# A change to a kernel

A Trainium2 kernel in raw Bass. Each change is traced through the code before it is run; then its result is given, and at the end why.

## The inputs

From the reference program:

~~~python
D_MODEL = 1024
BATCH = 1
SEQ = 256
DEPTH = 1
SSD_EXPAND = 2
SSD_D_INNER = SSD_EXPAND * D_MODEL
SSD_HEAD_DIM = 64
SSD_HEADS = SSD_D_INNER // SSD_HEAD_DIM
SSD_GROUPS = 4
SSD_HEADS_PER_GROUP = SSD_HEADS // SSD_GROUPS
SSD_STATE = 128
SSD_CONV = 4
SSD_CHUNK = 128
SSD_CONV_CH = SSD_D_INNER + 2 * SSD_GROUPS * SSD_STATE
SSD_DT_MIN = 0.001
SSD_DT_MAX = 0.1
DA_HEAD_DIM = 64
DA_HEADS = D_MODEL // (2 * DA_HEAD_DIM)
DA_V_DIM = 2 * DA_HEAD_DIM
DA_WIDTH = DA_HEADS * 2 * DA_HEAD_DIM
Q_BLOCK = 128
N_BRANCH = 2
D_FF = 2816
EPS = 1e-6
IN_SIZES = [SSD_D_INNER, SSD_CONV_CH, SSD_HEADS, DA_WIDTH, DA_WIDTH, DA_WIDTH, N_BRANCH * D_MODEL]
D_IN_PROJ = sum(IN_SIZES)
IN_SPLITS = np.cumsum(IN_SIZES)[:-1].tolist()
ROPE_THETA = 10000.0
BLOCK = 128
HEAD_DIM = 64
SWA_HEADS = 8
SWA_KV_HEADS = 2
SWA_GROUP = SWA_HEADS // SWA_KV_HEADS
WINDOW = 128
MLA_HEADS = 8
MLA_NOPE_DIM = 64
MLA_ROPE_DIM = 32
MLA_V_DIM = 64
MLA_QK_DIM = MLA_NOPE_DIM + MLA_ROPE_DIM
def setup_inputs(seed=0):
    out = dict(first_inputs(seed))
    for name, value in second_inputs(seed + 1).items():
        if name != "x":
            out[name + "_2"] = value
    return out
def setup_inputs(seed=0):
    import zlib
    import numpy as np
    out = dict(_drawn_inputs(seed))
    spreads = {}
    factors = {'gate_b': 8.0,
     'ssd_conv_b': 3.617,
     'ffn2_post_g': 3.24,
     'mix_norm_g_2': 8.0,
     'swa_sinks_2': 61.656,
     'q_norm_g_2': 8.0,
     'kv_norm_g_2': 8.0,
     'ffn_norm_g_2': 5.275,
     'final_norm_g_2': 8.237}
    for name, (base, spread) in spreads.items():
        noise = np.random.default_rng([zlib.crc32(name.encode()), seed]).standard_normal(out[name].shape)
        drawn = base * np.exp(spread * noise) if base else spread * noise
        out[name] = __import__('jax').numpy.asarray(drawn.astype(out[name].dtype))
    for name, factor in factors.items():
        out[name] = (out[name] * factor).astype(out[name].dtype)
    return out
~~~

## The kernel

This version passes the check below. Parts that the changes do not touch are left out, as marked.

~~~python
import math
from contextlib import ExitStack
import numpy as np
import concourse.bass as bass
from concourse import mybir
ALU = mybir.AluOpType
ACT = mybir.ActivationFunctionType
AX = mybir.AxisListType
F32 = mybir.dt.float32
F32R = mybir.dt.float32r
BF16 = mybir.dt.bfloat16
P = 128
D = 1024
KD = D // P
NT = 2
# ... lines 16 to 31 left out
RING = 5
UNIT = 2048
# ... lines 34 to 63 left out
U_END = U_FFN3 + len(FF)
# ... lines 65 to 94 left out
    m for m, (k, _, h) in enumerate(XZ) if k == "z" and h == 0)})
# ... lines 96 to 110 left out
N_COLS = _n
ROW = dict(dt_bias=0, a_log=32, skip=64, sinks=96)
N_ROWS = ROW["sinks"] + SWA_HEADS
def tables():
# ... lines 115 to 118 left out
    cols = dict(
# ... lines 120 to 124 left out
    for name, dim in (("a", HD), ("b", ROPE)):
        inv = np.float32(10000.0) ** (-np.arange(0, dim, 2, dtype=np.float32) / np.float32(dim))
        ang = (np.arange(TOK, dtype=np.float32)[:, None] * inv[None, :].astype(np.float32)).astype(np.float32)
        for f, fn in (("cos", np.cos), ("sin", np.sin)):
            t = fn(ang.astype(np.float64)).astype(np.float32)
            cols[f"{f}_{name}"] = t.reshape(NT, P, dim // 2).transpose(1, 0, 2).reshape(P, -1)
    at, n = {}, 0
    for k, v in cols.items():
        at[k] = (n, n + v.shape[1])
        n += v.shape[1]
    return np.concatenate([np.asarray(v, np.float32) for v in cols.values()], 1), at, n
TABLES, T_AT, N_TABLES = tables()
LAST = [slice(0, 384), slice(384, 768), slice(768, 1024)]
# ... lines 138 to 140 left out
        self.eng, self.sem, self.n = eng, sem, 0
# ... lines 142 to 150 left out
def program(nc, w, out):
    with ExitStack() as ctx:
        def sb(name, shape, dt=F32):
            return ctx.enter_context(nc.sbuf_tensor(name, shape, dt))
        def sem(name):
            return ctx.enter_context(nc.semaphore(name))
        WL = sb("WL", [P, RING, UNIT], F32R)
        RAW = nc.alloc_sbuf_tensor_at("RAW", [P, RING, UNIT], F32, offset=nc.sbuf_base - 4 * RING * UNIT)
        WH = sb("WH", [P, RING, UNIT], F32R)
        H = sb("H", [P, NT, D])
        XN = sb("XN", [P, NT, D])
        XT = sb("XT", [P, KD, 2, TOK], F32R)
# ... lines 163 to 172 left out
        COLS = sb("COLS", [P, N_COLS])
# ... lines 174 to 183 left out
        ACC = ctx.enter_context(nc.psum_tensor("ACC", [P, 4, 512], F32))
        PS = [ACC[:, i, :] for i in range(4)]
# ... lines 186 to 189 left out
        SUBLN = COLS[:, GC["subln"]:GC["subln"] + 1]
# ... lines 191 to 221 left out
            n = 10 * (q % 3)
            return [SM[:, n + 2 * k:n + 2 * k + 2] for k in range(5)]
        GPRE = SCR[:, 2048:3072]
        BC = XN[:].rearrange("p t c -> p (t c)")
        SQT = GAIN[:, 0:1024].rearrange("p (j t) -> p j t", j=4)
# ... lines 227 to 238 stand in the diff
        gain_loaded, gpre_loaded, tile_half = map(sem, ("gain_loaded", "pre_gain_loaded", "first_tile_of_pair"))
        chunk_half = sem("chunk_half")
        act_steps, dve_steps, pool_steps = sem("act_steps"), sem("dve_steps"), sem("pool_steps")
        rstd_ok, xn_ok, xn_turned, xt_hi, xt_lo = map(sem, ("rstd_ok", "xn_ok", "xn_turned", "xt_hi", "xt_lo"))
        ident_loaded = sem("ident_loaded")
# ... lines 244 to 281 left out
        def half_of(n):
            return slice((n % 2) * 512, (n % 2 + 1) * 512)
        def beside(r):
            return 2 if r in (2, 4, 6, 8) else 1
        def score_bank(q):
            return 7 if q < SWA_HEADS and q % 2 else 4
        def g2_bank(n, t):
            return (2, 0, 2, 0)[n] + t
# ... lines 290 to 296 stand in the diff
            return ((4, 0), (4, 5), (6, 7), (4, 5))[n][t]
        def in2_bank(n, t):
            return ((4, 5), (0, 1), (4, 5))[n][t]
        def z_bank(n, t):
# ... lines 301 to 309 left out
        def _(sp):
            def load(c, src, wide, at=0, total=None):
# ... lines 312 to 314 left out
                if c >= RING:
                    sp.wait_ge(w_used, c - RING + 1)
                sp.dma_start(RAW[:, s, 0:rows * total].rearrange("p (k c) -> p k c", c=total)[:, :, at:at + wide],
                             src.rearrange("(k p) c -> p k c", p=P)).then_inc(raw[s], 16)
            def half_load(c, h, src, ranges):
                at, total = 0, sum(n for _, n in ranges)
# ... lines 321 to 326 left out
            def ffn_loads(u0, gate, up, down):
                for n, (kind, j) in enumerate(FF):
# ... lines 329 to 336 left out
                    if u0 == U_FFN1 and n == 6:
                        sp.dma_start(TAB[:, P:], w["tables"][:, P:]).then_inc(tab_loaded, 16)
                        sp.dma_start(COLS[:, KD:], w["cols"][:, KD:]).then_inc(loaded, 16)
                        sp.dma_start(ROWS[:], w["rows"].partition_broadcast(P)).then_inc(loaded, 16)
# ... lines 341 to 347 left out
                for j in range(n):
                    load(u0 + j, src[256 * j:256 * (j + 1), :], D)
            x_in, x_out = (a.rearrange("o (t p) d -> p (o t) d", p=P) for a in (w["x"], out))
            sp.dma_start(H[:, 0, 0:512], x_in[:, 0, 0:512]).then_inc(x_loaded[0][0], 16)
# ... lines 352 to 358 stand in the diff
                    sp.dma_start(part[:, :, n * 256:(n + 1) * 256],
                                 src[512 + 256 * h:768 + 256 * h, 0:256].rearrange("(k p) c -> p k c", p=P)
                                 ).then_inc(second_loaded[h], 16)
            ffn_loads(U_FFN1, w["ffn1_w_gate"], w["ffn1_w_up"], w["ffn1_w_down"])
# ... lines 363 to 387 left out
            sp.wait_ge(out_ok, 1)
            sp.dma_start(x_out[:, 0, :], XN[:, 0, :]).then_inc(stored, 16)
            sp.wait_ge(out_ok, 2)
            sp.dma_start(x_out[:, 1, BY_ACT:], XN[:, 1, BY_ACT:]).then_inc(stored, 16)
            sp.wait_ge(stored, 48)
        @block.scalar
        def _(act):
            own = Steps(act, act_steps)
            splits = iter(range(U_END))
            def split_hi():
                c = next(splits, None)
# ... lines 399 to 402 left out
                nc.scalar.activation(WH[:, s, 0:n], RAW[:, s, 0:n], ACT.Copy).then_inc(w_hi, 1)
# ... lines 404 to 410 left out
            def h_rstd(n, t):
                if n:
                    act.wait_ge(h_done, NT * (n - 1) + t + 1)
                else:
                    for part in x_loaded[t]:
                        act.wait_ge(part, 16)
                own.wait() if own.n else None
                junk = JUNK if n in (0, 2, 4) else XN[:, t, :]
                own.link(nc.scalar.activation(junk, H[:, t, :], ACT.Square, accum_out=SS[:, t:t + 1]))
                own.link(nc.scalar.activation(RS[:, t:t + 1], SS[:, t:t + 1], ACT.Ln, scale=1.0 / D, bias=EPS))
                nc.scalar.activation(RS[:, t:t + 1], RS[:, t:t + 1], ACT.Exp, scale=-0.5).then_inc(rstd_ok, 1)
            def xn_hi(n, t):
                for q in range(2):
                    act.wait_ge(xn_turned, 4 * n + 2 * t + q + 1)
                    nc.scalar.activation(XTH[:, 4 * q:4 * q + 4, t * P:(t + 1) * P],
                                         PS[6 + q][:].rearrange("p (k c) -> p k c", k=4), ACT.Copy).then_inc(xt_hi, 1)
            def chunk_tile(a, b, t):
                act.wait_ge(w_used, b + 1) if t else act.wait_ge(chunk_half, CHUNK[a] + 1)
            def ffn(f, u0):
                n0 = FF_STEPS * f
                def low_parts(j, n):
# ... lines 432 to 434 left out
                    bank = 2 - 2 * n
                    nc.scalar.activation(LOW[n], TOP[:, bank:bank + 2, TOK:2 * TOK], ACT.Copy).then_inc(low_kept, 1)
# ... lines 437 to 439 left out
                def hidden_hi(j):
                    act.wait_ge(hidden_ok, (FF_STEPS - 1) * f + j)
                    if j == FF_STEPS - 1:
                        nc.scalar.activation(LASTH, US.rearrange("p (k c) -> p k c", k=4), ACT.Copy).then_inc(hT_hi, 1)
                    else:
                        nc.scalar.activation(KTH[:, half_of(j)], US, ACT.Copy).then_inc(hT_hi, 1)
# ... lines 446 to 453 left out
                nc.scalar.activation(KTH[:, half_of(0)], PS[3], ACT.Copy).then_inc(hT_hi, 1)
# ... lines 455 to 509 left out
            def kt_hi(n, prev_unit, scale=1.0):
                act.wait_ge(k_turned, n + 1)
                act.wait_ge(w_used, prev_unit)
                nc.scalar.activation(KTH[:, half_of(n)], PS[7][:], ACT.Copy, scale=scale).then_inc(k_hi, 1)
# ... lines 514 to 526 left out
                        split_hi()
                    elif j == 3:
                        split_hi()
            def x_hi(t, q):
                act.wait_ge(xn_turned, 2 * q + t + 1)
# ... lines 532 to 569 stand in the diff
            split_hi()
            nc.scalar.preload_act_table(ACT.Silu)
            ffn(0, U_FFN1)
            boundary(0, U_FFN1 + len(FF) - 1, True)
            def z_silu(n, a, b):
# ... lines 575 to 577 left out
            for m, (kind, n, h) in enumerate(XZ):
                c = U_XZ + m
                if kind == "x":
                    if n == 6:
                        act.wait_ge(cums, 1)
                        nc.scalar.activation(CUMT[:], PS[3][0:2 * SSD_HEADS, P:2 * P], ACT.Copy).then_inc(cum_kept, 1)
# ... lines 584 to 586 left out
                    for f in range(2):
                        j = 2 * n + f
                        tap = GC["conv_w"] + 3 * XBC_TILES + j
                        ins = nc.scalar.activation(CONV[:, f * TOK:(f + 1) * TOK],
                                                   PS[n % 2][:, f * TOK:(f + 1) * TOK], ACT.Identity,
                                                   scale=COLS[:, tap:tap + 1],
                                                   bias=COLS[:, GC["conv_b"] + j:GC["conv_b"] + j + 1])
# ... lines 594 to 609 left out
                else:
                    split_hi()
                    act.wait_ge(w_used, c + 1)
                    nc.scalar.activation(DT_LOW, PS[7][0:SSD_HEADS, TOK:2 * TOK], ACT.Copy).then_inc(dt_low, 1)
# ... lines 614 to 624 left out
            def qkv(u):
                n = u - U_QKV
                split_hi()
                if n == 13:
                    for t in range(NT):
                        chunk_tile(U_GATE0, U_GATE0 + 1, t)
                        nc.scalar.activation(BUF1[:, t, 0:512], PS[gate_bank(0, t)][:], ACT.Copy).then_inc(gate0_kept, 1)
                elif n == 12:
                    pass
                elif n < 8:
                    act.wait_ge(w_used, u + 1)
                    nc.scalar.activation(QK[:, 2 * (n % 4):2 * (n % 4) + 2, n // 4, :],
                                         PS[q_bank(n)][:].rearrange("p (f t) -> p f t", f=2),
                                         ACT.Copy).then_inc(qkv_kept, 1)
                elif n % 2:
                    for t in range(NT):
                        chunk_tile(u - 1, u, t)
                        nc.scalar.activation(V[:, t, (n - 9) * 256:(n - 7) * 256], PS[v_bank(n // 2 - 4, t)][:],
                                             ACT.Copy).then_inc(qkv_kept, 1)
            qkv(U_QKV)
            u = U_QKV + 1
            for r in range(9):
# ... lines 647 to 655 left out
                if r:
                    n = r - 1
                    if n % 2 == 0:
                        act.wait_ge(ssd_st, n + 1)
                        nc.scalar.activation(STATE, PS[6][:], ACT.Copy).then_inc(state_ok, 1)
# ... lines 661 to 669 left out
            for h in range(9):
                if h:
                    act.wait_ge(p_turned, h)
                    nc.scalar.activation(PT, PS[6][:, 0:384], ACT.Copy).then_inc(p_kept, 1)
                if h < 8:
# ... lines 675 to 679 left out
                    for m in range(2):
                        for i, ks in enumerate((slice(0, P), slice(P, 3 * P))):
# ... lines 682 to 717 left out
            def heads_hi(p):
# ... lines 719 to 723 left out
                nc.scalar.activation(KTH[:, (p % 4) * TOK:(p % 4 + 1) * TOK], PS[6][:, 0:TOK], ACT.Copy).then_inc(o2_hi, 1)
# ... lines 725 to 730 left out
            def uq_keep(n):
                act.wait_ge(w_used, U_UQ + n + 1)
                for t in range(NT):
                    nc.scalar.activation(QM[:, t, 4 * n:4 * n + 4, :].rearrange("p h c -> p (h c)"),
                                         PS[2 - 2 * n + t][:, 0:384], ACT.Copy).then_inc(q_kept, 1)
            def swa_keep(r):
                act.wait_ge(swa_turned, r + 1)
                dst = GAIN[:, r * 512:(r + 1) * 512]
                nc.scalar.activation(dst, PS[(6, 7, 6)[r]][:], ACT.Copy).then_inc(swa_kept, 1)
# ... lines 740 to 744 left out
            def kv_keep(t):
                act.wait_ge(w_used, U_UKV + 1) if t else act.wait_ge(kv_half, 1)
                for h in range(2):
                    nc.scalar.activation(V[:, t, h * 512:(h + 1) * 512], PS[2 * t + h][:], ACT.Copy).then_inc(kv_kept, 1)
            for q in range(6):
                if q % 2:
                    for t in range(NT):
                        chunk_tile(U_IN2 + q - 1, U_IN2 + q, t)
                        nc.scalar.activation(PROJ[:, t, q // 2 * 512:q // 2 * 512 + IN2_W[q // 2]],
                                             PS[in2_bank(q // 2, t)][:, 0:IN2_W[q // 2]], ACT.Copy).then_inc(proj_kept, 1)
# ... lines 755 to 791 left out
            def mla_keep(r):
                act.wait_ge(mla_turned, r + 1)
                nc.scalar.activation(QK[0:MLA_QK, r, :, :], PS[7][0:MLA_QK, :].rearrange("p (a t) -> p a t", a=2),
                                     ACT.Copy).then_inc(mla_kept, 1)
            for q in range(18):
# ... lines 797 to 822 left out
                if 1 <= q <= 16:
# ... lines 824 to 826 left out
                    nc.scalar.activation(PT2[(q - 1) % 2], PS[5][:, 0:384], ACT.Copy).then_inc(p2_kept, 1)
# ... lines 828 to 833 left out
            for p, a in enumerate(LAST):
                act.wait_ge(last_half, p + 1)
                own.wait()
                own.link(nc.scalar.activation(JUNK[:, a], H[:, 1, a], ACT.Square, accum_out=SS[:, 1 + p:2 + p]))
# ... lines 838 to 844 left out
            nc.scalar.activation(XN[:, 1, 0:BY_ACT], XN[:, 1, 0:BY_ACT], ACT.Copy, scale=RS[:, 1:2]).then_inc(out_act, 1)
            act.wait_ge(out_act, 1)
            act.dma_start(out.rearrange("o (t p) d -> p (o t) d", p=P)[:, 1, 0:BY_ACT],
                          XN[:, 1, 0:BY_ACT]).then_inc(stored, 16)
        @block.gpsimd
        def _(pool):
            def gain(name, n=1):
# ... lines 852 to 857 stand in the diff
            pool.wait_ge(h_done, NT)
            gain("ssd_norm_g", 2)
            pool.dma_start(XDT[:, 0:256], w["lam"].partition_broadcast(P)).then_inc(lam_loaded, 16)
            pool.wait_ge(loaded, 32)
# ... lines 862 to 915 left out
        def _(dve):
            own = Steps(dve, dve_steps)
            tt, ts, stt = nc.vector.tensor_tensor, nc.vector.tensor_scalar, nc.vector.scalar_tensor_tensor
            splits = iter(range(U_END))
            def split_lo():
                c = next(splits, None)
# ... lines 922 to 924 left out
                dve.wait_ge(w_hi, c + 1)
                tt(WL[:, s, 0:n], RAW[:, s, 0:n], WH[:, s, 0:n].bitcast(F32), ALU.subtract).then_inc(w_lo, 1)
            def split_beside(m):
                c = next(splits)
                dve.wait_ge(w_hi, c + 1)
                for h in range(2):
                    a = slice(h * UNIT // 2, (h + 1) * UNIT // 2)
                    if U_IN2 + 2 == c:
                        a = slice(h * WIDTH[c] // 2, (h + 1) * WIDTH[c] // 2)
                    ins = tt(WL[:, slot(c), a], RAW[:, slot(c), a], WH[:, slot(c), a].bitcast(F32), ALU.subtract)
                    ins.then_inc(w_lo if h else beside_lo, 1)
            def xn(n, t):
# ... lines 937 to 941 left out
                for q in range(2):
                    a = slice(q * 512, (q + 1) * 512)
                    if n in (1, 3):
                        ins = stt(XN[:, t, a], H[:, t, a], RS[:, t:t + 1], GPRE[:, a], ALU.mult, ALU.mult)
                    else:
                        ins = tt(XN[:, t, a], H[:, t, a], GPRE[:, a], ALU.mult)
                    ins.then_inc(xn_ok, 1)
            def xn_lo(n, t):
                for q in range(2):
                    dve.wait_ge(xt_hi, 4 * n + 2 * t + q + 1)
                    a = (slice(None), slice(4 * q, 4 * q + 4), slice(t * P, (t + 1) * P))
                    tt(XTL[a], PS[6 + q][:].rearrange("p (k c) -> p k c", k=4), XTH[a].bitcast(F32),
                       ALU.subtract).then_inc(xt_lo, 1)
            def ffn(f, u0):
# ... lines 956 to 958 left out
                def sums(j, n, dst):
                    dve.wait_ge(low_kept, 2 * ((FF_STEPS - 1) * f + j - 1) + n + 1)
                    bank = 2 - 2 * n
                    tt(by_block(dst), TOP[:, bank:bank + 2, 0:TOK], LOW[n], ALU.add).then_inc((gate_sum, up_sum)[n], 1)
# ... lines 963 to 965 left out
                def hidden_lo(j):
                    dve.wait_ge(hT_hi, n0 + j + 1)
                    if j == FF_STEPS - 1:
                        tt(LASTL, US.rearrange("p (k c) -> p k c", k=4), LASTH.bitcast(F32),
                           ALU.subtract).then_inc(hT_lo, 1)
                    else:
                        tt(KTL[:, half_of(j)], US, KTH[:, half_of(j)].bitcast(F32), ALU.subtract).then_inc(hT_lo, 1)
# ... lines 973 to 978 left out
                tt(KTL[:, half_of(0)], PS[3], KTH[:, half_of(0)].bitcast(F32), ALU.subtract).then_inc(hT_lo, 1)
# ... lines 980 to 1008 left out
            def residual(m, t):
                dve.wait_ge(y_rs, NT * post_no[m] + t + 1)
                own.wait()
                stt(H[:, t, :], TB, RS[:, 8 + t:9 + t], H[:, t, :],
                    ALU.mult, ALU.add).then_inc(h_done, 1)
            def residual_normed(m, t):
# ... lines 1015 to 1017 left out
                for q in range(2):
                    a = slice(q * 512, (q + 1) * 512)
                    ins = stt(H[:, t, a], TB[:, a], RS[:, 8 + t:9 + t], H[:, t, a], ALU.mult, ALU.add)
# ... lines 1021 to 1025 left out
                    tt(XN[:, t, a], H[:, t, a], GPRE[:, a], ALU.mult).then_inc(xn_ok, 1)
            def add_h(m, unit, t):
                dve.wait_ge(tile_half, HALF[unit - 1]) if t == 0 else dve.wait_ge(w_used, unit + 1)
                for h in range(2):
                    s = H[:, t, h * 512:(h + 1) * 512]
# ... lines 1031 to 1065 left out
            def kt_lo(n, scale=None):
                dve.wait_ge(k_hi, n + 1)
                if scale is None:
                    ins = tt(KTL[:, half_of(n)], PS[7][:], KTH[:, half_of(n)].bitcast(F32), ALU.subtract)
                else:
                    ins = stt(KTL[:, half_of(n)], PS[7][:], scale, KTH[:, half_of(n)].bitcast(F32), ALU.mult, ALU.subtract)
                ins.then_inc(k_lo, 1)
            def chunk_tile(a, b, t):
                dve.wait_ge(w_used, b + 1) if t else dve.wait_ge(chunk_half, CHUNK[a] + 1)
            def products(n0, u0, n, scale=None, turned=False):
                for j in range(n):
                    if j or not turned:
                        kt_lo(n0 + j, scale)
                    if n0 == 8:
                        if 0 < j < n - 1:
                            split_lo()
                    elif j != 2:
                        split_lo()
# ... lines 1084 to 1095 stand in the diff
                for k in range(4):
                    dve.wait_ge(x_first, k + 1) if k < 3 else dve.wait_ge(xt_hi, 1)
                    ins = stt(XTL[:, k, 0:P], x_turned_at(0, k), COLS[:, k:k + 1], XTH[:, k, 0:P].bitcast(F32),
                              ALU.mult, ALU.subtract)
                    ins.then_inc(x_first_lo, 1) if k < 3 else ins.then_inc(xt_lo, 1)
                    a = slice(k * 512, (k + 1) * 512)
# ... lines 1102 to 1119 stand in the diff
            dve.wait_ge(loaded, 32)
            dve.wait_ge(tab_loaded, 16)
            own.link(ts(SUBLN, SUBLN, 1.0 - LAM_INIT, None, ALU.mult))
            boundary(0, U_FFN1 + len(FF) - 1, 1)
            def x_keep(m):
# ... lines 1125 to 1144 left out
            def decay_rates():
# ... lines 1146 to 1159 left out
                own.link(tt(SM[:, 38:39], SM[:, 37:38], SM[:, 36:37], ALU.subtract))
# ... lines 1161 to 1163 left out
            for m, (kind, n, h) in enumerate(XZ):
# ... lines 1165 to 1168 left out
                if kind == "x":
                    dve.wait_ge(conv_1, n + 1)
                    for back in (1, 2, 3):
                        for f in range(2):
                            j = GC["conv_w"] + (CONV_K - 1 - back) * XBC_TILES + 2 * n + f
                            dst = CONV[:, f * TOK + back:(f + 1) * TOK]
                            ins = stt(dst, PS[n % 2][:, f * TOK:(f + 1) * TOK - back], COLS[:, j:j + 1], dst,
# ... lines 1176 to 1198 left out
            for r in range(9):
                if r < 8:
                    g, c = divmod(r, 2)
                    xs = BUF1[:, c, g * GW:(g + 1) * GW]
                    hs = slice(c * 32 + g * HPG, c * 32 + (g + 1) * HPG)
# ... lines 1204 to 1285 left out
            def first_merge(gates, b, signal):
                t, cols = b // 2, slice((b % 2) * 512, (b % 2 + 1) * 512)
                tt(V[:, t, cols], PS[b][:], gates[:, t, cols], ALU.mult).then_inc(signal, 1)
# ... lines 1289 to 1315 left out
            for n in range(4):
# ... lines 1317 to 1320 left out
                cols = slice(n * 512, (n + 1) * 512)
# ... lines 1322 to 1361 left out
            def latent_lo(name, banks, first, last):
                for j, (bank, k) in enumerate(banks):
                    dve.wait_ge(lat_hi, first if j < 2 else last)
                    ins = stt(KTL[:, j * TOK:(j + 1) * TOK], PS[bank][:, k * TOK:(k + 1) * TOK],
                              COLS[:, GC[name] + j:GC[name] + j + 1], KTH[:, j * TOK:(j + 1) * TOK].bitcast(F32),
                              ALU.mult, ALU.subtract)
# ... lines 1368 to 1420 left out
            def heads_lo(p):
                dve.wait_ge(o2_hi, p + 1)
                a = slice((p % 4) * TOK, (p % 4 + 1) * TOK)
                tt(KTL[:, a], PS[6][:, 0:TOK], KTH[:, a].bitcast(F32), ALU.subtract).then_inc(o2_lo, 1)
# ... lines 1425 to 1454 left out
            stt(XN[:, 0, :], H[:, 0, :], RS[:, 0:1], GAIN[:, 0:D], ALU.mult, ALU.mult).then_inc(out_ok, 1)
            dve.wait_ge(w_used, U_END - 1)
            for p, a in enumerate(LAST):
                own.inc(tt(H[:, 1, a], ACC[:, 2:4, :].rearrange("p b c -> p (b c)")[:, a], H[:, 1, a], ALU.add))
            for p, a in enumerate(LAST):
                dve.wait_ge(w_used, U_END) if p == 2 else dve.wait_ge(end_half, p + 1)
                own.wait()
                tt(H[:, 1, a], PS[4 + p][:, 0:a.stop - a.start], H[:, 1, a], ALU.add).then_inc(last_half, 1)
            for p, a in enumerate(LAST):
                dve.wait_ge(last_half, p + 1)
                tt(XN[:, 1, a], H[:, 1, a], GAIN[:, a], ALU.mult).then_inc(out_gained, 1)
# ... lines 1466 to 1469 left out
        def _(pe):
            mm = nc.tensor.matmul
            def turn_normed(n, t, q):
                pe.wait_ge(xn_ok, 4 * (n - 1) + 2 * t + q + 1)
                if t:
                    pe.wait_ge(xt_lo, 4 * n + q + 1)
                for k in range(4):
                    j = 4 * q + k
# ... lines 1478 to 1488 stand in the diff
                turn_normed(n, 0, 1)
            def norm(n, c, beside=None):
                pe.wait_ge(w_lo, c + 1)
                pe.wait_ge(xt_hi, 4 * n + 1)
                ps = PS[4][:, 0:chunk_width(c)]
                for k in range(4):
                    mm(ps, x_hi(k, 0), w_part(WH, c, k), start=k == 0, stop=False)
                    mm(ps, x_hi(k, 0), w_part(WL, c, k), start=False, stop=False)
                pe.wait_ge(xt_lo, 4 * n + 1)
                for k in range(4):
                    mm(ps, x_lo(k, 0), w_part(WH, c, k), start=False, stop=False)
                pe.wait_ge(w_lo, c + 2)
                pe.wait_ge(xt_lo, 4 * n + 2)
                if beside:
                    half(c + 1, 1, 0, 4).then_inc(chunk_half, 1)
# ... lines 1504 to 1506 left out
                    pe.wait_ge(w_lo, c + 3)
                    beside(1)
                else:
# ... lines 1510 to 1512 left out
                    half(c + 1, 1, 0, 4, range(ks, 4)).then_inc(chunk_half, 1)
                turn_normed(n, 1, 1)
                pe.wait_ge(xt_lo, 4 * n + 3)
                half(c, 0, 1, 5).then_inc(w_used, 1)
                pe.wait_ge(xt_lo, 4 * n + 4)
# ... lines 1518 to 1520 left out
            def w_part(part, c, k):
                n = chunk_width(c)
                return part[:, slot(c), k * n:(k + 1) * n]
# ... lines 1524 to 1527 left out
            def half(c, h, t, bank, ks=range(4)):
                for k in ks:
                    ins = parts(PS[bank][:, 0:chunk_width(c)], x_hi(4 * h + k, t), x_lo(4 * h + k, t),
                                w_part(WH, c, k), w_part(WL, c, k), h == 0 and k == 0, h == 1 and k == 3)
                return ins
            def first_half(c, banks, free=None):
                pe.wait_ge(w_lo, c + 1)
# ... lines 1535 to 1539 left out
            def second_half(c, banks):
                pe.wait_ge(w_lo, c + 1)
                half(c, 1, 0, banks[0]).then_inc(chunk_half, 1)
                half(c, 1, 1, banks[1]).then_inc(w_used, 1)
            def parts(ps, stat_hi, stat_lo, mov_hi, mov_lo, first, last):
                mm(ps, stat_hi, mov_hi, start=first, stop=False)
                mm(ps, stat_hi, mov_lo, start=False, stop=False)
                return mm(ps, stat_lo, mov_hi, start=False, stop=last)
            def channels(c, bank, between=None):
                s = slot(c)
                pe.wait_ge(w_lo, c + 1)
                for f in range(2):
                    if f and between:
                        between()
                    for k in range(KD):
                        ws = slice(k * 256 + f * P, k * 256 + (f + 1) * P)
                        ins = parts(PS[bank][:, f * TOK:(f + 1) * TOK], WH[:, s, ws], WL[:, s, ws],
                                    XTH[:, k, :], XTL[:, k, :], k == 0, k == KD - 1)
                ins.then_inc(w_used, 1)
            def step_sizes(c):
                pe.wait_ge(w_lo, c + 1)
                blocks = [slice(k * SSD_HEADS, (k + 1) * SSD_HEADS) for k in range(KD)]
                for k, ws in enumerate(blocks):
                    mm(PS[7][0:SSD_HEADS, :], WH[:, slot(c), ws], XT[:, k, :, :].rearrange("p u t -> p (u t)"), start=k == 0,
                       stop=False)
                for k, ws in enumerate(blocks):
                    ins = mm(PS[7][0:SSD_HEADS, TOK:2 * TOK], WL[:, slot(c), ws], XTH[:, k, :], start=False,
                             stop=k == KD - 1)
# ... lines 1568 to 1574 left out
            def rows_part(c, order, first, last, banks=0, half=0):
                s = slot(c)
                for k, t in order:
                    a = slice(half * 512 + k * TOK + t * P, half * 512 + k * TOK + (t + 1) * P)
                    hi, lo = (LASTH[:, 2 * k + t], LASTL[:, 2 * k + t]) if half == 2 else (KTH[:, a], KTL[:, a])
                    for h in range(2):
                        ws = slice(k * D + h * 512, k * D + (h + 1) * 512)
                        ins = parts(PS[banks + 2 * t + h][:], hi, lo, WH[:, s, ws], WL[:, s, ws],
                                    first and k == 0, last and k == 1)
                return ins
            def rows(c, first, last, banks=0, half=0, by_tile=None, tile_free=None):
                pe.wait_ge(w_lo, c + 1)
                if by_tile or tile_free:
                    for t in range(NT):
                        if tile_free:
                            tile_free(t)
                        ins = rows_part(c, [(0, t), (1, t)], first, last, banks, half)
                        if by_tile and t == 0:
                            ins.then_inc(by_tile, 1)
                else:
                    ins = rows_part(c, [(k, t) for k in range(2) for t in range(NT)], first, last, banks, half)
                ins.then_inc(w_used, 1)
            def ffn(f, u0, then=None):
                n0 = FF_STEPS * f
                def block(c, b, bank):
                    pe.wait_ge(w_lo, c + 1)
                    blocks = [slice(k * 256 + b * P, k * 256 + (b + 1) * P) for k in range(KD)]
                    for k, ws in enumerate(blocks):
                        mm(PS[bank], WH[:, slot(c), ws], XT[:, k, :, :].rearrange("p u t -> p (u t)"), start=k == 0,
                           stop=False)
                    for k, ws in enumerate(blocks):
                        ins = mm(PS[bank][:, TOK:2 * TOK], WL[:, slot(c), ws], XTH[:, k, :], start=False, stop=k == KD - 1)
# ... lines 1607 to 1640 left out
                for t in range(NT):
                    for n in range(3):
                        c = u0 + FF_AT["d", s + n]
                        pe.wait_ge(w_lo, c + 1)
                        pe.wait_ge(hT_lo, n0 + s + n + 1)
                        half_at = 2 if n == 2 else (s + n) % 2
                        if t and n == 2 and f == 2:
                            for p, a in enumerate(LAST):
                                for k in range(2):
                                    ws = slice(k * D + a.start, k * D + a.stop)
                                    ins = parts(PS[4 + p][:, 0:a.stop - a.start], LASTH[:, 2 * k + 1], LASTL[:, 2 * k + 1],
                                                WH[:, slot(c), ws], WL[:, slot(c), ws], k == 0, k == 1)
# ... lines 1653 to 1670 left out
            def pair_rows(u, i, t, half, first, last, then=None):
                c = u + i
                pe.wait_ge(w_lo, c + 1)
                s = slot(c)
                for k in range(2):
                    a = slice(half * 512 + (2 * i + k) * P, half * 512 + (2 * i + k + 1) * P)
                    if k and then:
                        then()
                    for h in range(2):
                        ws = slice(k * D + h * 512, k * D + (h + 1) * 512)
                        ins = parts(PS[2 * t + h][:], KTH[:, a], KTL[:, a], WH[:, s, ws], WL[:, s, ws],
                                    first and i == 0 and k == 0, last and i == 1 and k == 1)
# ... lines 1683 to 1701 left out
            def turn_rows(n, src, k0):
                if n:
                    pe.wait_ge(k_lo, n)
                for k in range(2):
                    for t in range(NT):
                        ins = nc.tensor.transpose(PS[7][:, k * TOK + t * P:k * TOK + (t + 1) * P],
                                                  src[:, t, (k0 + k) * P:(k0 + k + 1) * P], IDENT)
# ... lines 1709 to 1733 stand in the diff
            pe.wait_ge(zeros_ok, 1)
# ... lines 1735 to 1741 stand in the diff
            def turn_x(n):
                pe.wait_ge(conv_silu, n + 1)
                if n >= 2:
                    pe.wait_ge(x_kept, n - 1)
                for f in range(2):
# ... lines 1747 to 1837 left out
            for h in range(9):
                if h == 8:
                    pe.wait_ge(s_ready, 8)
                    pe.wait_ge(w_lo, gate_unit(1) + 1)
# ... lines 1842 to 1905 left out
            def up_queries(n):
                c = U_UQ + n
                pe.wait_ge(w_lo, c + 1)
# ... lines 1909 to 1927 left out
            def g2_piece(n, h, t):
                c = U_G2[n] + h
                pe.wait_ge(w_lo, c + 1)
# ... lines 1931 to 1933 left out
                elif h:
                    ins.then_inc(chunk_half, 1)
            def kv_piece(t):
                c = U_UKV
                pe.wait_ge(w_lo, c + 1)
# ... lines 1939 to 1945 left out
            def mla_piece(n, t, first_out=False):
                c = U_OMLA + n
                pe.wait_ge(w_lo, c + 1)
# ... lines 1949 to 2021 left out
            def cover(q):
# ... lines 2023 to 2047 left out
                elif q in (11, 12):
# ... lines 2049 to 2051 left out
                    for i in range(2):
                        pe.wait_ge(w_lo, U_OSWA + i + 1)
# ... lines 2054 to 2063 left out
                else:
                    pe.wait_ge(o2_lo, 6)
                    pe.wait_ge(acc_read, 8)
                    pe.wait_ge(w_lo, U_OMLA + 1)
# ... lines 2068 to 2105 left out
def kernel(**inputs):
# ... lines 2107 to 2111 left out
    cols = [tiles(v[k][0]) for k in ("ffn1_pre_g", "q_norm_g_2", "kv_norm_g_2", "da_subln_g", "ssd_conv_b")]
# ... lines 2113 to 2129 left out
~~~

## The check

Each version is built for the chip and then run in the instruction-level simulator with its race detector on. The run must end, and the outputs must be finite and agree with the reference within bounds. A version can fail by a data race, a semaphore race, a deadlock, NaN or inf, wrong values, a read of memory that it has not written, or a refusal by the build. The simulator fills memory that was never written with NaN and refuses most reads of bytes that still belong to an earlier tile. The race detector takes semaphore waits and drains, with what follows from them, as order. Queue order serves between TensorE's matmuls and transposes, except in the row-tile case below; on another engine it does not order a compute instruction's write after an earlier compute instruction's read, whatever the distance. It also counts as data races, when nothing orders them, two engines on one PSUM bank and 32-partition quadrant, reads included; two matmuls from different row tiles of one tiling mode into one bank and quadrant; and two Pool instructions in which different Q7 cores both read or both write the same 16 partitions, the cores being counted from each operand's start partition. A wait on an engine's compute instruction covers its earlier compute instructions. Most reads of SBUF or PSUM bytes last written under another tensor's name are refused, padding included.

## Change 1, to the kernel above

~~~diff
--- before.py
+++ after.py
@@ -227,12 +227,13 @@
         SKT = GAIN[:, 1024:1536].rearrange("p (j t) -> p j t", j=2)
         raw = [sem(f"weights_loaded{i}") for i in range(RING)]
         w_hi, w_lo, w_used = sem("weights_hi"), sem("weights_lo"), sem("weights_used")
-        x_loaded = [[sem("x_loaded0_first"), sem("x_loaded0_second")], [sem("x_loaded1")]]
+        x_loaded = [[sem(f"x_loaded{t}_{part}") for part in ("first", "second")] for t in range(NT)]
         first_loaded = [sem(f"first_unit_loaded{k}") for k in range(4)]
         second_loaded = [sem(f"second_unit_loaded{h}") for h in range(2)]
         cols_loaded, zeros_ok = sem("norm_columns_loaded"), sem("zeros_ok")
         second_hi, second_lo, x_first = sem("second_unit_hi"), sem("second_unit_lo"), sem("first_rows_hi")
-        x_first_lo = sem("first_rows_lo")
+        x_first_lo, x_first_turned = sem("first_rows_lo"), sem("first_rows_turned")
+        x_block_hi, x_block_lo = sem("other_rows_first_blocks_hi"), sem("other_rows_first_blocks_lo")
         loaded, tab_loaded, stored = sem("loaded"), sem("tables_loaded"), sem("stored")
         lam_loaded = sem("lam_loaded")
         first_hi, first_lo = sem("first_unit_hi"), sem("first_unit_lo")
@@ -290,7 +291,8 @@
         def x_turned_at(t, k):
             if t == 0 and k < 4:
                 return PS[(6, 7, 2, 3)[k]][:, 0:P]
-            return PS[{(0, 1): 0, (1, 0): 1, (1, 1): 6}[t, k // 4]][:, k % 4 * P:(k % 4 + 1) * P]
+            bank = {(1, 0): (0, 1), (0, 1): (7, 2), (1, 1): (6, 3)}[t, k // 4][k % 4 // 2]
+            return PS[bank][:, k % 2 * P:(k % 2 + 1) * P]
         def gate_unit(n):
             return U_GATE + 2 * n - 2 if n else U_GATE0
         def gate_bank(n, t):
@@ -352,7 +354,9 @@
             for k in range(4):
                 sp.dma_start(RAW[:, 0, k * 512:k * 512 + 256],
                              w["ffn1_w_gate"][k * P:(k + 1) * P, 0:256]).then_inc(first_loaded[k], 16)
-            sp.dma_start(H[:, 1, :], x_in[:, 1, :]).then_inc(x_loaded[1][0], 16)
+            sp.dma_start(H[:, 1, 0:512], x_in[:, 1, 0:512]).then_inc(x_loaded[1][0], 16)
+            sp.dma_start(H[:, 0, 512:1024], x_in[:, 0, 512:1024]).then_inc(x_loaded[0][1], 16)
+            sp.dma_start(H[:, 1, 512:1024], x_in[:, 1, 512:1024]).then_inc(x_loaded[1][1], 16)
             for h in range(2):
                 part = RAW[:, 1, h * 1024:(h + 1) * 1024].rearrange("p (k c) -> p k c", c=512)
                 for n, src in enumerate((w["ffn1_w_gate"], w["ffn1_w_up"])):
@@ -532,38 +536,37 @@
                 for k in range(4 * q, 4 * q + 4):
                     ins = nc.scalar.activation(XTH[:, k, t * P:(t + 1) * P], x_turned_at(t, k), ACT.Copy,
                                                scale=COLS[:, k:k + 1])
-                ins.then_inc(xt_hi, 1)
+                    if k % 2:
+                        ins.then_inc(xt_hi if k % 4 == 3 else x_block_hi, 1)
             def first_hi_parts():
                 next(splits)
                 act.wait_ge(cols_loaded, 16)
-                act.wait_ge(xn_turned, 1)
                 for k in range(4):
+                    act.wait_ge(x_first_turned, k + 1) if k < 3 else act.wait_ge(xn_turned, 1)
                     ins = nc.scalar.activation(XTH[:, k, 0:P], x_turned_at(0, k), ACT.Copy, scale=COLS[:, k:k + 1])
                     ins.then_inc(x_first, 1) if k < 3 else ins.then_inc(xt_hi, 1)
                     act.wait_ge(first_loaded[k], 32)
                     a = slice(k * 512, (k + 1) * 512)
                     ins = nc.scalar.activation(WH[:, 0, a], RAW[:, 0, a], ACT.Copy)
                     ins.then_inc(first_hi, 1) if k < 3 else ins.then_inc(w_hi, 1)
-            def second_unit_hi():
-                next(splits)
-                for h in range(2):
-                    act.wait_ge(second_loaded[h], 32)
-                    a = slice(h * 1024, (h + 1) * 1024)
-                    nc.scalar.activation(WH[:, 1, a], RAW[:, 1, a], ACT.Copy).then_inc(w_hi if h else second_hi, 1)
+            def second_unit_hi(h):
+                if h:
+                    next(splits)
+                act.wait_ge(second_loaded[h], 32)
+                for k in range(2 * h, 2 * h + 2):
+                    a = slice(k * 512, (k + 1) * 512)
+                    nc.scalar.activation(WH[:, 1, a], RAW[:, 1, a], ACT.Copy).then_inc(w_hi if k == 3 else second_hi, 1)
             act.dma_start(IDENT, w["tables"][:, 0:P]).then_inc(ident_loaded, 16)
             for k in range(4):
-                if k == 1:
-                    act.dma_start(COLS[:, 0:KD], w["cols"][:, 0:KD]).then_inc(cols_loaded, 16)
                 act.dma_start(RAW[:, 0, k * 512 + 256:(k + 1) * 512],
                               w["ffn1_w_up"][k * P:(k + 1) * P, 0:256]).then_inc(first_loaded[k], 16)
-            act.dma_start(H[:, 0, 512:1024],
-                          w["x"].rearrange("o (t p) d -> p (o t) d", p=P)[:, 0, 512:1024]).then_inc(x_loaded[0][1], 16)
             ln_exp()
             first_hi_parts()
             x_hi(1, 0)
             x_hi(0, 1)
-            second_unit_hi()
+            second_unit_hi(0)
             x_hi(1, 1)
+            second_unit_hi(1)
             split_hi()
             h_rstd(0, 0)
             h_rstd(0, 1)
@@ -852,6 +855,7 @@
                 pool.dma_start(GAIN[:, 0:n * D], w[name].partition_broadcast(P)).then_inc(gain_loaded, 16)
             def pre_gain(name):
                 pool.dma_start(GPRE, w[name].partition_broadcast(P)).then_inc(gpre_loaded, 16)
+            pool.dma_start(COLS[:, 0:KD], w["cols"][:, 0:KD]).then_inc(cols_loaded, 16)
             pool.wait_ge(hT_hi, 2)
             gain("ffn1_post_g")
             pre_gain("mix_pre_g")
@@ -1084,12 +1088,14 @@
                         if j == 1:
                             split_lo()
             def x_lo(t, q):
-                dve.wait_ge(xt_hi, 2 * q + t + 1)
                 for k in range(4 * q, 4 * q + 4):
+                    n = 2 * q + t
+                    dve.wait_ge(x_block_hi, n) if k % 4 < 2 else dve.wait_ge(xt_hi, n + 1)
                     a = XTH[:, k, t * P:(t + 1) * P]
                     ins = stt(XTL[:, k, t * P:(t + 1) * P], x_turned_at(t, k), COLS[:, k:k + 1], a.bitcast(F32),
                               ALU.mult, ALU.subtract)
-                ins.then_inc(xt_lo, 1)
+                    if k % 2:
+                        ins.then_inc(xt_lo if k % 4 == 3 else x_block_lo, 1)
             def first_lo_parts():
                 next(splits)
                 dve.wait_ge(cols_loaded, 16)
@@ -1102,18 +1108,21 @@
                     dve.wait_ge(first_hi, k + 1) if k < 3 else dve.wait_ge(w_hi, 1)
                     ins = tt(WL[:, 0, a], RAW[:, 0, a], WH[:, 0, a].bitcast(F32), ALU.subtract)
                     ins.then_inc(first_lo, 1) if k < 3 else ins.then_inc(w_lo, 1)
-            def second_unit_lo():
-                next(splits)
-                for h in range(2):
-                    dve.wait_ge(w_hi, 2) if h else dve.wait_ge(second_hi, 1)
-                    a = slice(h * 1024, (h + 1) * 1024)
-                    tt(WL[:, 1, a], RAW[:, 1, a], WH[:, 1, a].bitcast(F32), ALU.subtract).then_inc(w_lo if h else second_lo, 1)
+            def second_unit_lo(h):
+                if h:
+                    next(splits)
+                for k in range(2 * h, 2 * h + 2):
+                    dve.wait_ge(w_hi, 2) if k == 3 else dve.wait_ge(second_hi, k + 1)
+                    a = slice(k * 512, (k + 1) * 512)
+                    tt(WL[:, 1, a], RAW[:, 1, a], WH[:, 1, a].bitcast(F32),
+                       ALU.subtract).then_inc(w_lo if k == 3 else second_lo, 1)
             nc.vector.memset(XN[:, 0, 0:TOK], 0.0).then_inc(zeros_ok, 1)
             first_lo_parts()
             x_lo(1, 0)
             x_lo(0, 1)
-            second_unit_lo()
+            second_unit_lo(0)
             x_lo(1, 1)
+            second_unit_lo(1)
             split_lo()
             split_lo()
             ffn(0, U_FFN1)
@@ -1478,11 +1487,13 @@
                     ins = nc.tensor.transpose(PS[6 + q][:, k * P:(k + 1) * P], XN[:, t, j * P:(j + 1) * P], IDENT)
                 ins.then_inc(xn_turned, 1)
             def turn_input(t, q):
-                pe.wait_ge(x_loaded[t][-1 if t else q], 16)
+                pe.wait_ge(x_loaded[t][q], 16)
                 if t and q:
                     pe.wait_ge(xt_lo, 1)
                 for k in range(4 * q, 4 * q + 4):
                     ins = nc.tensor.transpose(x_turned_at(t, k), H[:, t, k * P:(k + 1) * P], IDENT)
+                    if not (t or q) and k < 3:
+                        ins.then_inc(x_first_turned, 1)
                 ins.then_inc(xn_turned, 1)
             def first_tile(n):
                 turn_normed(n, 0, 0)
@@ -1709,25 +1720,26 @@
                 ins.then_inc(k_turned, 1)
             def first_norm(c):
                 for k in range(4):
-                    if k < 3:
-                        pe.wait_ge(first_lo, k + 1)
-                        pe.wait_ge(x_first_lo, k + 1)
-                    else:
-                        pe.wait_ge(w_lo, c + 1)
-                        pe.wait_ge(xt_lo, 1)
+                    pe.wait_ge(x_first_lo, k + 1) if k < 3 else pe.wait_ge(xt_lo, 1)
+                    pe.wait_ge(first_lo, k + 1) if k < 3 else pe.wait_ge(w_lo, c + 1)
                     half(c, 0, 0, 4, (k,))
-                    if k in (1, 2):
-                        turn_input(2 - k, k - 1)
-                turn_input(1, 1)
-                pe.wait_ge(xt_lo, 2)
-                half(c, 0, 1, 5).then_inc(w_used, 1)
-                pe.wait_ge(second_lo, 1)
-                pe.wait_ge(xt_lo, 3)
-                half(c + 1, 1, 0, 4, (0, 1))
-                pe.wait_ge(w_lo, c + 2)
-                half(c + 1, 1, 0, 4, (2, 3)).then_inc(chunk_half, 1)
-                pe.wait_ge(xt_lo, 4)
-                half(c + 1, 1, 1, 5).then_inc(w_used, 1)
+                    if k in (0, 2):
+                        turn_input(1 - k // 2, k // 2)
+                for k in range(4):
+                    pe.wait_ge(x_block_lo, 1) if k < 2 else pe.wait_ge(xt_lo, 2)
+                    ins = half(c, 0, 1, 5, (k,))
+                    if k == 1:
+                        turn_input(1, 1)
+                ins.then_inc(w_used, 1)
+                for h in range(2):
+                    for t in range(NT):
+                        for k in (2 * h, 2 * h + 1):
+                            if t == 0:
+                                pe.wait_ge(second_lo, k + 1) if k < 3 else pe.wait_ge(w_lo, c + 2)
+                            pe.wait_ge(xt_lo, 3 + t) if h else pe.wait_ge(x_block_lo, 2 + t)
+                            ins = half(c + 1, 1, t, 4 + t, (k,))
+                        if h:
+                            ins.then_inc(w_used if t else chunk_half, 1)
             def idle_products(n):
                 for _ in range(n):
                     mm(PS[5][:, 0:TOK], XN[:, 0, 0:P], XN[:, 0, 0:TOK], start=True, stop=True)
@@ -1735,7 +1747,7 @@
             idle_products(3)
             pe.wait_ge(ident_loaded, 16)
             turn_input(0, 0)
-            idle_products(2)
+            idle_products(1)
             first_norm(U_FFN1)
             ffn(0, U_FFN1, then=lambda: first_tile(1))
             norm(1, U_XZ, lambda h: half(U_XZ + 2, 0, 0, z_bank(1, 0), range(2 * h, 2 * h + 2)))
~~~

### Trace

1. Hunks in order.
 - Semaphores: `x_loaded` becomes 2×2; `x_first_turned`, `x_block_hi` and `x_block_lo` are new.
 - `x_turned_at`: (1,0) goes to banks 0,1, (0,1) to banks 7,2 and (1,1) to banks 6,3, two 128-column blocks each. (0,0) stays on 6,7,2,3.
 - SP: three H loads replace one.
 - ACT: `x_hi` signals per pair, `first_hi_parts` waits per block, `second_unit_hi(h)` is split by k, and the COLS and H loads leave its queue.
 - Pool: the load of COLS[:, 0:KD] is its first instruction.
 - DVE: `x_lo`, `second_unit_lo(h)`.
 - PE: `turn_input` waits and increments, `first_norm` is reordered, and there is one idle product fewer.

2. H loads. [0][0] is the kept load of H[:,0,0:512]. The new loads are H[:,1,0:512] into [1][0], H[:,0,512:1024] into [0][1] and H[:,1,512:1024] into [1][1]. The four cover H once. PE waits `x_loaded[t][q]` at 16 and turns blocks 4q..4q+3, which is exactly columns 512q..512q+511. `h_rstd(0, t)` loops over both parts. Each semaphore has one DMA, so 16 means all of it has landed.

3. COLS. The Pool DMA writes columns 0..7, and SP later writes `COLS[:, KD:]`, which is disjoint. The printed early readers are `first_hi_parts` and `first_lo_parts`; both still wait `cols_loaded` at 16 before their loops, and `x_hi`/`x_lo` follow on the same queues. The DMA is a plain fp32 copy, legal from Pool, and no wait precedes it there.

4. PE order by hand.
 - `turn_input(0,0)`: k=0→bank 6, 1→7, 2→2, 3→3, with `x_first_turned` 1,2,3 and then `xn_turned` 1.
 - Idle product in bank 5.
 - `first_norm` k=0: waits `x_first_lo` 1 and `first_lo` 1, product in bank 4, then `turn_input(1,0)` (1-0, 0) into banks 0,1, `xn_turned` 2.
 - k=1: waits 2 and 2.
 - k=2: waits 3 and 3, product, then `turn_input(0,1)` into banks 7,2, `xn_turned` 3.
 - k=3: `xt_lo` 1, `w_lo` 1.
 - Tile 1: k=0,1 at `x_block_lo` 1, `turn_input(1,1)` into banks 6,3, `xn_turned` 4, then k=2,3 at `xt_lo` 2, `w_used` 1.
 The ACT waits of `x_hi` are 2q+t+1: 2 for (1,0), 3 for (0,1), 4 for (1,1). They match.

5. Can `turn_input(0,1)` overwrite bank 7 or 2 while k=1 or k=2 of tile 0 is still read? PE has passed `x_first_lo` 3, which DVE raises only after its reads of banks 6,7,2. Each DVE read waits `x_first` k+1, raised by ACT's read. Both readers are finished. ACT may then be reading bank 3, which this turn does not touch.

6. Can `turn_input(1,1)` hit a reader on bank 6 or 3? Bank 3's k=3 was read by ACT, then by DVE, which raised `xt_lo` 1; PE waited that at k=3 and again inside `turn_input`. Bank 6 was closed by `x_first_lo` 1. The readers active meanwhile hold banks 0,1 or 7,2. The order holds.

7. Does ACT share a bank with DVE? In `first_hi_parts`, ACT on k=1 reads bank 7 while DVE on k=0 reads bank 6. PE writes k=1 in bank 7 while ACT reads bank 6, and ACT reads bank 7 only at `x_first_turned` 2. In `x_hi(1,0)` ACT reads k=0,1 in bank 0 and raises `x_block_hi` 1, then reads k=2,3 in bank 1. DVE reads bank 0 from `x_block_hi` 1, and bank 1 only from `xt_hi` 2. For (0,1), bank 7 opens at `x_block_hi` 2 and bank 2 at `xt_hi` 3; for (1,1), bank 6 at 3 and bank 3 at `xt_hi` 4. When ACT runs ahead to the next group, its banks differ from those DVE still reads. The split in pairs follows the bank map.

8. Counts. `xt_hi`: `first_hi_parts` gives 1, then 2,3,4 at k%4==3. `x_block_hi` runs 1,2,3 at k=1,5,5. DVE mirrors both with `xt_lo` and `x_block_lo`. The totals of `xt_hi`, `xt_lo` and `xn_turned` stay at 4, so later `4 * n + ...` waits keep their meaning. Each new semaphore has one incrementing engine.

9. Second unit on ACT: `second_unit_hi(0)` waits `second_loaded[0]` at 32 and raises `second_hi` 1,2. After `x_hi(1,1)`, call (1) takes `next(splits)` = 1, waits `second_loaded[1]`, raises `second_hi` 3 at k=2 and `w_hi` 2 at k=3. On DVE, k=0,1,2 wait 1,2,3 and k=3 waits `w_hi` 2; it raises `second_lo` 1,2,3 and `w_lo` 2. No generic split falls between the two calls, so the next split takes unit 2 on both engines. RAW shares WL's bytes. DVE writes WL[1, 512k..] in place only after ACT read those 512 columns; each 512 columns are read as RAW once by each engine, before DVE writes WL. No RAW read follows a WL write on a block.

10. PE over the second unit.
 - h=0,t=0: k=0,1 wait `second_lo` 1,2 and `x_block_lo` 2, which covers blocks 4,5 of tile 0.
 - h=0,t=1: `x_block_lo` 3; the weights were already waited on this queue.
 - h=1,t=0: k=2 waits `second_lo` 3, k=3 waits `w_lo` 2, both with `xt_lo` 3; `chunk_half` follows.
 - h=1,t=1: `xt_lo` 4, then `w_used` 2.
 After `chunk_half` only bank 5 is written, so a reader of bank 4 is safe. `w_used` 1 follows the last read of slot 0.

11. Accumulation. In bank 4, start is at h==0,k==0 and stop at h==1,k==3; bank 5 has the same pair and starts after the idle products. The transposes between them land in other banks, and `first_mm` clears only its own bank. Interleaving tiles 0 and 1 in the second unit uses banks 4 and 5 separately, so no group loses its bits.

12. Is there a cycle? ACT's `x_hi(1,1)` needs `turn_input(1,1)`, which needs `x_block_lo` 1, `w_lo` 1 and H. Those need only earlier ACT, DVE and PE work and the loads. DVE's `x_lo(0,1)` needs `xn_turned` 3, issued after `first_norm` k=2, whose needs lie in `first_lo_parts`. PE at the second unit needs `second_lo` 1, behind `x_lo(0,1)`, which does not wait for it. DVE `second_unit_lo(0)` needs ACT's (0), which stands before `x_hi(1,1)`. The chain goes one way.

13. After `first_norm`, banks 2, 3 and 7 were used by later tiles than before. PE passed `xt_lo` 4 before `ffn`, so every DVE read, and the ACT read behind it, has ended before PE writes those banks. JUNK's definition is left out, and its place in `h_rstd(0, t)` on ACT is after the same calls as before. Four more semaphores are added; the full count is not printed, though the Trainium skill gives 256 per core.

14. Weighing: no fault was found. The riskiest new access is PE's write of banks 7 and 2 for tile 0's second half, closed by `pe.wait_ge(x_first_lo, k + 1)` at k=2. Next is the paired sharing of banks between ACT and DVE, closed by `dve.wait_ge(x_block_hi, n) if k % 4 < 2 else dve.wait_ge(xt_hi, n + 1)`. The version is expected to pass; what doubt remains lies in unprinted lines.

Verdict before the run: it passes the check (chance of passing: 89 in 100).

### Result

The version passed the check. It also gave the right result on a Trainium2 chip.

## Why change 1 passed

A near version failed with a data race:

~~~text
PsumBankConflict: PSUM bank conflict (core 0): DVE READ(ACC) and the earlier Activation READ(ACC) both use PSUM bank 1, partitions 0-31, and nothing orders them: the earlier instruction is Activation instruction #17 and engine DVE is only synchronized with Activation instructions through #14.
Prior Instruction I-474 : ACT Activation out=[dt.float32r@XT_set+1664:[[4096, 128], [1, 128]]] in=[dt.float32@ACC_set+896:[[2048, 128], [1, 128]], 0, dt.float32@COLS_set+3:[[134, 128], [1, 1]], 0] func=ActivationFunctionType.Copy  update:S[xt_hi]++1
[cut]
~~~

From that version to this one (the hunks that bear on the fault; 3 others are left out):

~~~diff
--- before.py
+++ after.py
@@ -292,5 +292,6 @@
             if t == 0 and k < 4:
                 return PS[(6, 7, 2, 3)[k]][:, 0:P]
-            return PS[{(0, 1): 0, (1, 0): 1, (1, 1): 6}[t, k // 4]][:, k % 4 * P:(k % 4 + 1) * P]
+            bank = {(1, 0): (0, 1), (0, 1): (7, 2), (1, 1): (6, 3)}[t, k // 4][k % 4 // 2]
+            return PS[bank][:, k % 2 * P:(k % 2 + 1) * P]
         def gate_unit(n):
             return U_GATE + 2 * n - 2 if n else U_GATE0
@@ -536,5 +537,6 @@
                     ins = nc.scalar.activation(XTH[:, k, t * P:(t + 1) * P], x_turned_at(t, k), ACT.Copy,
                                                scale=COLS[:, k:k + 1])
-                    ins.then_inc(x_block_hi, 1) if k % 4 < 3 else ins.then_inc(xt_hi, 1)
+                    if k % 2:
+                        ins.then_inc(xt_hi if k % 4 == 3 else x_block_hi, 1)
             def first_hi_parts():
                 next(splits)
@@ -1089,9 +1091,10 @@
                 for k in range(4 * q, 4 * q + 4):
                     n = 2 * q + t
-                    dve.wait_ge(x_block_hi, 3 * n - 2 + k % 4) if k % 4 < 3 else dve.wait_ge(xt_hi, n + 1)
+                    dve.wait_ge(x_block_hi, n) if k % 4 < 2 else dve.wait_ge(xt_hi, n + 1)
                     a = XTH[:, k, t * P:(t + 1) * P]
                     ins = stt(XTL[:, k, t * P:(t + 1) * P], x_turned_at(t, k), COLS[:, k:k + 1], a.bitcast(F32),
                               ALU.mult, ALU.subtract)
-                    ins.then_inc(x_block_lo, 1) if k % 4 < 3 else ins.then_inc(xt_lo, 1)
+                    if k % 2:
+                        ins.then_inc(xt_lo if k % 4 == 3 else x_block_lo, 1)
             def first_lo_parts():
                 next(splits)
~~~

The likeliest break is ACT and DVE reading one PSUM bank together. `x_hi` and `x_lo` now hand blocks over before the group of four is finished, so DVE starts while ACT continues. The line that keeps this right is `bank = {(1, 0): (0, 1), (0, 1): (7, 2), (1, 1): (6, 3)}[t, k // 4][k % 4 // 2]`. Blocks 0 and 1 of a group share one bank and blocks 2 and 3 another, and `if k % 2:` signals only when ACT has left a bank.

The near version put all four blocks of (1, 0) in bank 1 and signalled `x_block_hi` after each of the first three and `xt_hi` after the fourth. The message's ACT read is at ACC+896, which is bank 1 plus 384, with COLS+3 and an `xt_hi` increment: block 3 of `x_hi(1, 0)`. DVE was synchronized only through instruction #14, three earlier, so that is likely block 0. DVE's read is then likely block 0 too, through `dve.wait_ge(x_block_hi, 3 * n - 2 + k % 4)`.

The rule comes from the message and the check. The Trainium skill's PSUM page agrees: two engines on one bank and quadrant collide on trn2, reads against reads included. The near version on a chip: not run.

The trace in hindsight. The forecast was right. Step 7 decided it: bank 0 opens to DVE at `x_block_hi` 1 and bank 1 only at `xt_hi` 2, and the near version's message names exactly that hazard. Steps 5 and 6 close the reuse of banks 7, 2, 6 and 3 by later transposes through `x_first_lo` 3, `x_first_lo` 1 and `xt_lo` 1; recounted, they hold. The counts in step 8, the second-unit waits in steps 9 and 10, and the four added semaphores in step 13 also hold. Steps that leaned on left-out lines: step 13, for `JUNK` and the full semaphore count; the passing run settles both for the simulator, and the chip run gave the right result.

To carry over. When a handoff of PSUM blocks between two reading engines is made finer than before, check that each signal falls where the first engine leaves a whole bank; disjoint columns of one bank do not separate two engines.
